# A change to a kernel

A Trainium2 kernel in Tile. Each change is traced through the code before it is run; then its result is given, and at the end why.

## The inputs

From the reference program:

~~~python
D_MODEL = 1024
BATCH = 1
SEQ = 2048
DEPTH = 1
N_MIXERS = 2
N_HEADS = 16
HEAD_DIM = D_MODEL // N_HEADS
KV_LATENT = D_MODEL // 4
IDX_HEADS = 8
IDX_DIM = 64
TOPK_MAX = 256
Q_BLOCK = 128
POOL_WINDOWS = (2, 4, 8, 16)
POOL_GROUPS = len(POOL_WINDOWS)
POOL_GROUP_DIM = D_MODEL // POOL_GROUPS
D_FF = -(-(8 * D_MODEL) // (3 * 256)) * 256
Q_COLS = N_HEADS * HEAD_DIM
QIDX_COLS = IDX_HEADS * IDX_DIM
A_IN_DIM = Q_COLS + KV_LATENT + QIDX_COLS + IDX_DIM + IDX_HEADS
N_A_LAYERS = (DEPTH + N_MIXERS - 1) // N_MIXERS
N_B_LAYERS = DEPTH // N_MIXERS
DEEPNORM_ALPHA = (2 * DEPTH) ** 0.25
DEEPNORM_BETA = (8 * DEPTH) ** -0.25
LN_EPS = 1e-5
RMS_EPS = 1e-6
kernel_name = 'hybrid_dsa_pool_deepnorm'
_drawn_inputs = setup_inputs
def setup_inputs(seed: int = 0) -> dict:
    key = jax.random.key(seed)
    ks = jax.random.split(key, 17)
    nrm = jax.random.normal
    f32 = jnp.float32
    d = D_MODEL
    return {
        'x': nrm(ks[0], (BATCH, SEQ, d), f32),
        'a_w_in': nrm(ks[1], (N_A_LAYERS, d, A_IN_DIM), f32) * d ** -0.5,
        'a_w_uk': nrm(ks[2], (N_A_LAYERS, N_HEADS, KV_LATENT, HEAD_DIM), f32) * KV_LATENT ** -0.5,
        'a_w_uv': nrm(ks[3], (N_A_LAYERS, N_HEADS, KV_LATENT, HEAD_DIM), f32) * KV_LATENT ** -0.5,
        'a_kv_norm_g': 1.0 + 0.02 * nrm(ks[4], (N_A_LAYERS, KV_LATENT), f32),
        'a_w_o': nrm(ks[5], (N_A_LAYERS, Q_COLS, d), f32) * (Q_COLS ** -0.5) * DEEPNORM_BETA,
        'b_w_in': nrm(ks[6], (N_B_LAYERS, d, d), f32) * d ** -0.5,
        'b_w_grp': nrm(ks[7], (N_B_LAYERS, POOL_GROUPS, POOL_GROUP_DIM, POOL_GROUP_DIM), f32) * POOL_GROUP_DIM ** -0.5,
        'b_scale': 1.0 + 0.1 * nrm(ks[8], (N_B_LAYERS, d), f32),
        'b_w_o': nrm(ks[9], (N_B_LAYERS, d, d), f32) * (d ** -0.5) * DEEPNORM_BETA,
        'f_w_gu': nrm(ks[10], (DEPTH, d, 2 * D_FF), f32) * d ** -0.5,
        'f_w_down': nrm(ks[11], (DEPTH, D_FF, d), f32) * (D_FF ** -0.5) * DEEPNORM_BETA,
        'ln_mix_g': 1.0 + 0.02 * nrm(ks[12], (DEPTH, d), f32),
        'ln_mix_b': 0.02 * nrm(ks[13], (DEPTH, d), f32),
        'ln_ffn_g': 1.0 + 0.02 * nrm(ks[14], (DEPTH, d), f32),
        'ln_ffn_b': 0.02 * nrm(ks[15], (DEPTH, d), f32),
    }
def setup_inputs(seed=0):
    import zlib
    import numpy as np
    out = dict(_drawn_inputs(seed))
    spreads = {}
    factors = {'a_kv_norm_g': 8.0,
     'ln_mix_g': 2.771,
     'ln_ffn_g': 8.252,
     'ln_ffn_b': 8.229,
     'ln_mix_b': 6.164}
    for name, (base, spread) in spreads.items():
        noise = np.random.default_rng([zlib.crc32(name.encode()), seed]).standard_normal(out[name].shape)
        drawn = base * np.exp(spread * noise) if base else spread * noise
        out[name] = jnp.asarray(drawn.astype(out[name].dtype))
    for name, factor in factors.items():
        out[name] = (out[name] * factor).astype(out[name].dtype)
    return out
~~~

## The kernel

This version passes the check below. Parts that the changes do not touch are left out, as marked.

~~~python
import itertools
import math
from contextlib import ExitStack
import numpy as np
import concourse.bass as bass
import concourse.tile as tile
from concourse import mybir
from concourse.masks import make_identity
F32 = mybir.dt.float32
F32R = mybir.dt.float32r
F16 = mybir.dt.float16
BF16 = mybir.dt.bfloat16
I32 = mybir.dt.int32
U16 = mybir.dt.uint16
AF = mybir.ActivationFunctionType
ALU = mybir.AluOpType
AX = mybir.AxisListType
PSUM = bass.MemoryType.PSUM
DRAM = bass.MemoryType.DRAM
P = 128
D = 1024
T = 2048
KT = D // P
H = 16
HD = 64
NPAIR = H // 2
C = 256
IH = 8
TOPK = 256
DFF = 2816
NFF = DFF // P
NB = T // P
QUART = 512
NQUART = T // QUART
BPQ = QUART // P
ALPHA = 2.0 ** 0.25
NEG = -1.0e30
OFF_Q, OFF_C, OFF_QI, OFF_KI, OFF_WI = 0, 1024, 1280, 1792, 1856
WCOLS = 1056
XB = 8
NHI, NLO = 2, 3
ORDER = "i0 w0 k0 h0 i1 k1 i2 k2 i3 k3 h3 h2 h1".split()
BITS = {0: [(2, 3)], 1: [(4, 5), (6, 7)], 2: [(8, 9), (10, 11)], 3: [(12, 13), (14, 15)]}
SIGNS = {0: [], 1: [], 2: [], 3: []}
def chunks(n):
    assert n <= 1024 and n != 640
    return [(0, n)] if n <= 512 else [(0, 512), (512, n - 512)]
def wide(n):
    if n == 640:
        c = 384
    elif n <= 1024:
        return [(0, n)]
    else:
        c = {1152: 768, 1280: 768, 1408: 896, 1536: 768, 1664: 768, 1792: 896}.get(n, 1024)
    return [(0, c), (c, n - c)]
def trunk(tc, x, w_in, w_uk, w_uv, kv_g, w_o, w_gu, w_down, lm_g, lm_b, lf_g, lf_b, out, stop=99):
    nc = tc.nc
    store = nc.scalar
    es = ExitStack()
    cst = es.enter_context(tc.tile_pool(name="cst", bufs=1))
    dram = es.enter_context(tc.tile_pool(name="dram", bufs=1, space=DRAM))
    class Banks:
        def __init__(self, name, **tags):
            self.tags = tags
            self.name = name
        def __enter__(self):
            self.cm = tc.tile_pool(name=self.name, bufs=1, space=PSUM, reuse_waits="tile")
            self.pool = self.cm.__enter__()
            return self
        def __exit__(self, *a):
            return self.cm.__exit__(*a)
        def __call__(self, tag):
            n, w = self.tags[tag]
            return self.pool.tile([P, 512 * w], F32, name=tag, tag=tag, bufs=n)
    ident = cst.tile([P, P], F32, name="ident")
    make_identity(nc, ident)
    phalf = cst.tile([P, 1], F32, name="phalf")
    nc.vector.memset(phalf, -0.5)
    one = cst.tile([P, 1], F32, name="one")
    nc.vector.memset(one, 1.0)
    qis = dram.tile([2, IH * HD, T], F32, name="qis")
    qs = dram.tile([NPAIR, 2, P, T], F32, name="qs")
    ks = dram.tile([NPAIR, 2, P, T], F32, name="ks")
    vs = dram.tile([T, D], F32, name="vs")
    os_ = dram.tile([NPAIR, P, T], F32, name="os_")
    hs = dram.tile([T, D], F32, name="hs")
    ht = [dram.tile([KT, P, QUART], F32, name=f"ht{q}") for q in range(NQUART)]
    gs = dram.tile([NFF, P, T], F32, name="gs")
    wkv = dram.tile([4, 2, P, D], F32, name="wkv")
    xs = dram.tile([NQUART, KT, 2, P, QUART], F32, name="xs")
    def f(ap):
        return ap.bitcast(F32)
    def split_lo(lo, src, hi, eng=None):
        (eng or nc.vector).tensor_tensor(out=lo, in0=src, in1=f(hi), op=ALU.subtract)
    def rsqrt_small(pool, var, eps, scale, tag):
        v, y, t, z = (pool.tile([P, 1], F32, name=tag + c, tag=tag + c, bufs=3) for c in "vytz")
        nc.vector.tensor_scalar(out=v, in0=var, scalar1=scale, scalar2=eps, op0=ALU.mult, op1=ALU.add)
        nc.gpsimd.tensor_tensor(out=y, in0=v, in1=phalf, op=ALU.pow)
        nc.vector.tensor_tensor(out=t, in0=y, in1=y, op=ALU.mult)
        nc.vector.tensor_tensor(out=t, in0=t, in1=v, op=ALU.mult)
        nc.vector.tensor_scalar(out=t, in0=t, scalar1=-0.5, scalar2=1.5, op0=ALU.mult, op1=ALU.add)
        nc.vector.tensor_tensor(out=z, in0=t, in1=y, op=ALU.mult)
        return z
    def wview(t, dims):
        n = int(np.prod(dims))
        pat = {2: "p (a b) -> p a b", 3: "p (a b c) -> p a b c"}[len(dims)]
        return t[:, :n].rearrange(pat, **dict(zip("abc", dims)))
    def load_split(pool, tag, dims, loads, nraw=2, nhi=NHI, nlo=NLO, cols=WCOLS):
        raw = pool.tile([P, cols], F32, name=tag + "raw", tag=tag + "raw", bufs=nraw)
        hi = pool.tile([P, cols], F32R, name=tag + "hi", tag=tag + "hi", bufs=nhi)
        lo = pool.tile([P, cols], F32R, name=tag + "lo", tag=tag + "lo", bufs=nlo)
        n = int(np.prod(dims))
        for fn, src in loads:
            nc.sync.dma_start(out=fn(wview(raw, dims)), in_=src)
        nc.gpsimd.tensor_scalar(out=hi[:, :n], in0=raw[:, :n], scalar1=1.0, scalar2=1.0, op0=ALU.mult, op1=ALU.mult)
        split_lo(lo[:, :n], raw[:, :n], hi[:, :n], nc.gpsimd)
        return wview(hi, dims), wview(lo, dims)
    def transposed(pool, bk, tag, src, t0, bufs, natbufs=2, nat=None, spill=None):
        his, los = [], []
        for kt in range(KT):
# ... lines 121 to 125 left out
            else:
                xt = pool.tile([P, BPQ, P], F32, name=tag + "n", tag=tag + "n", bufs=natbufs)
# ... lines 128 to 132 left out
            hi = pool.tile([P, QUART], F32R, name=tag + "h", tag=tag + "h", bufs=bufs)
            lo = pool.tile([P, QUART], F32R, name=tag + "l", tag=tag + "l", bufs=bufs)
# ... lines 135 to 142 left out
    def reloaded(pool, tag, src, bufs):
        his, los = [], []
        for kt in range(KT):
            hi = pool.tile([P, QUART], F32R, name=tag + "h", tag=tag + "h", bufs=bufs)
            lo = pool.tile([P, QUART], F32R, name=tag + "l", tag=tag + "l", bufs=bufs)
            nc.sync.dma_start(out=f(hi), in_=src[kt, 0])
            nc.sync.dma_start(out=f(lo), in_=src[kt, 1])
            his.append(hi)
            los.append(lo)
        return his, los
    def mm3(o, terms):
        n = len(terms)
        for i, (lh, ll, rh, rl) in enumerate(terms):
            nc.tensor.matmul(o, lhsT=lh, rhs=rh, start=(i == 0), stop=False)
            nc.tensor.matmul(o, lhsT=lh, rhs=rl, start=False, stop=False)
            nc.tensor.matmul(o, lhsT=ll, rhs=rh, start=False, stop=(i == n - 1))
    w3 = w_in.rearrange("(kt p) c -> p kt c", p=P)
    class at:
        def __init__(self, p):
            self.new = p
        def __enter__(self):
            self.p = tc.cur_priority
            tc.cur_priority = self.new
        def __exit__(self, *a):
            tc.cur_priority = self.p
    def later():
        return at(tc.cur_priority + 1000000)
    mark = {}
    def kv_weights():
        for i, w in enumerate((w_uk, w_uv)):
            u3 = w.rearrange("h (kt p) d -> p kt h d", p=P)
            for g in range(2):
                raw, hi, lo = S[7 + g][:, :D], S[9][:, :D].bitcast(F32R), S[10][:, :D].bitcast(F32R)
                for k in range(2):
                    nc.sync.dma_start(out=wview(raw, (2, 8, HD))[:, k], in_=u3[:, k, 8 * g:8 * g + 8, :])
                nc.scalar.copy(hi, raw)
                split_lo(lo, raw, hi)
                store.dma_start(out=wkv[2 * i + g, 0], in_=f(hi))
                store.dma_start(out=wkv[2 * i + g, 1], in_=f(lo))
    def kv_load(pp, i):
        hi = pp.tile([P, WCOLS], F32R, name="whi", tag="whi", bufs=NHI)
        lo = pp.tile([P, WCOLS], F32R, name="wlo", tag="wlo", bufs=NLO)
        nc.sync.dma_start(out=f(hi)[:, :D], in_=wkv[i, 0])
        nc.sync.dma_start(out=f(lo)[:, :D], in_=wkv[i, 1])
        return wview(hi, (2, 8, HD)), wview(lo, (2, 8, HD))
    def evac(pp, o, scale, dst, tok):
        raw = pp.tile([P, QUART], F32, name="evr", tag="evr", bufs=2)
        hi = pp.tile([P, QUART], F32R, name="evh", tag="evh", bufs=2)
        lo = pp.tile([P, QUART], F32R, name="evl", tag="evl", bufs=2)
        nc.scalar.activation(raw, o, AF.Copy, scale=scale)
        nc.scalar.copy(hi, raw)
        nc.gpsimd.tensor_tensor(out=lo, in0=raw, in1=f(hi), op=ALU.subtract)
        store.dma_start(out=dst[0, :, tok], in_=f(hi))
        store.dma_start(out=dst[1, :, tok], in_=f(lo))
    def proj_tile(pp, bk, xx, loads):
        xh, xl = xx
        wh, wl = load_split(pp, "w", (KT, P), loads)
        o = bk("mm")
        mm3(o, [(wh[:, k, :], wl[:, k, :], xh[k], xl[k]) for k in range(KT)])
        return o
    def index_part(pp, bk, st, t):
        t0 = t * QUART
# ... lines 205 to 211 left out
        kh = pp.tile([P, QUART], F32R, name="kh", tag="evh", bufs=2)
# ... lines 213 to 222 left out
        cth = pp.tile([P, 2, QUART], F32R, name="cth")
        ctl = pp.tile([P, 2, QUART], F32R, name="ctl")
        st["ct"] = cth, ctl
        for a in range(BPQ):
# ... lines 227 to 231 left out
            sq = pp.tile([P, C], F32, name="sq", tag="cn", bufs=2)
            ss = pp.tile([P, 1], F32, name="ss", tag="ss", bufs=4)
            nc.scalar.activation(sq, cb[:, :C], AF.Square, accum_out=ss)
            rs = rsqrt_small(pp, ss, 1e-6, 1.0 / C, "rms")
            cn = pp.tile([P, C], F32, name="cn", tag="cn", bufs=2)
# ... lines 237 to 244 left out
    def scores(pp, bk, st, b):
        q0 = b * P
        wi = st["wi"][b]
        for h in range(IH):
            if h % 4 == 0:
                qd = pp.tile([P, 2, 4, P], F32R, name="qd", tag="qd", bufs=2)
# ... lines 251 to 254 left out
            for (w0, wn) in wide((b + 1) * P):
# ... lines 256 to 259 left out
                rl = pp.tile([P, 1024], F32, name="rl", tag="rl", bufs=2)
# ... lines 261 to 267 left out
        nc.gpsimd.affine_select(out=dg, in_=dg, pattern=[[-1, P]], compare_op=ALU.is_ge, fill=NEG, base=0, channel_multiplier=1)
    def heads_part(pp, bk, st, t, xx):
        t0 = t * QUART
        tok = slice(t0, t0 + QUART)
        if xx is None:
            xx = reloaded(pp, "x", xs[t], XB)
        for j in range(NPAIR):
            o = proj_tile(pp, bk, xx, [(lambda v: v, w3[:, :, j * P:(j + 1) * P])])
            evac(pp, o, 0.125, qs[j], tok)
    def kv_part(pp, bk, st, t):
        t0 = t * QUART
# ... lines 279 to 287 left out
        for g in range(2):
            wh, wl = kv_load(pp, 2 + g)
            for a in range(BPQ):
# ... lines 291 to 293 left out
                ve = pp.tile([P, 512], F32, name="ve", tag="evl", bufs=2)
                nc.scalar.copy(ve, o)
                store.dma_start(out=vs[t0 + a * P:t0 + (a + 1) * P, g * 512:(g + 1) * 512], in_=ve)
    def small(tk, tag, dt=F32, m=1, bufs=2):
        return tk.tile([P, m], dt, name=tag, tag=tag, bufs=bufs)
    def col(t, i):
        return t[:, i:i + 1]
    def topk_bits(tk, grp):
        n = len(grp)
        u = []
        for b in grp:
            L = (b + 1) * P
            v = tk.tile([P, T], BF16, name="v16", tag="v16", bufs=4)
# ... lines 307 to 309 left out
        ft = tk.tile([P, T], F32, name="ft", tag="ft", bufs=1)
        def count(data, thr):
            for i, b in enumerate(grp):
                L = (b + 1) * P
                nc.vector.tensor_scalar(out=ft.bitcast(data[i].dtype)[:, :L], in0=data[i][:, :L], scalar1=col(thr, i), scalar2=None,
                                        op0=ALU.is_ge, op1=ALU.add, accum_out=col(cnt, i))
# ... lines 316 to 334 left out
        lo = []
        for i, b in enumerate(grp):
            L = (b + 1) * P
            nc.vector.tensor_scalar(out=ft[:, :L], in0=S[b], scalar1=col(basef, i), scalar2=col(topf, i), op0=ALU.max, op1=ALU.min)
            v = tk.tile([P, T], U16, name="u16", tag="v16", bufs=4)
# ... lines 340 to 351 left out
    def topk_signs(tk, b):
        L = (b + 1) * P
        ps_ = tk.tile([P, T], BF16, name="sj", tag="v16", bufs=4)
        sm, g = small(tk, "ssum", bufs=4), small(tk, "sg", I32, bufs=4)
        nf = small(tk, "nf", I32, bufs=4)
        def signs(bias):
            nc.scalar.activation(ps_[:, :L], S[b], AF.Sign, bias=bias, accum_out=sm)
# ... lines 359 to 367 left out
        ft = tk.tile([P, T], F32, name="ft", tag="ft", bufs=1)
        fb, sgn, lo, hi, lo2, thr = (small(tk, "t" + k, I32) for k in ("fb", "sgn", "lo", "hi", "lo2", "thr"))
# ... lines 370 to 385 left out
    def select(tk, b, thr, ft):
        L = (b + 1) * P
        nthr, sgn, neq, r = (small(tk, "s" + k) for k in ("nthr", "sgn", "neq", "r"))
        nc.vector.tensor_scalar(out=nthr, in0=thr, scalar1=-1.0, scalar2=None, op0=ALU.mult)
        s = tk.tile([P, T], BF16, name="s", tag="v16", bufs=4)
        u = tk.tile([P, T], BF16, name="u", tag="v16", bufs=4)
# ... lines 392 to 399 left out
    def attention(ap, bk, qlo, nk, nsm):
        part = max(w for b in range(qlo // P, nk // P) for _, w in wide((b + 1) * P))
        pcopy = nc.scalar.copy if nk < T else nc.any.tensor_copy
        for j in range(NPAIR):
            mark["pair"] = tc.cur_priority
            kk = []
            for e in range(2):
                kt_ = ap.tile([P, nk], F32R, name="kk", tag="kk", bufs=4)
# ... lines 408 to 410 left out
            vv = ap.tile([P, nk // P, P], F32, name="vv", tag="vv", bufs=2)
            nc.sync.dma_start(out=vv, in_=vs[0:nk, j * P:(j + 1) * P].rearrange("(a p) c -> p a c", p=P))
            for g in range((nk - qlo) // 256):
# ... lines 414 to 416 left out
                su = ap.tile([P, 2, 2, 2], F32, name="su", tag="su", bufs=2)
                rsum = ap.tile([P, 4], F32, name="rsum", tag="rsum", bufs=2)
                for e in range(2):
                    slope = float(np.float32(2.0 ** (-8.0 * (2 * j + e + 1) / H)))
                    qd = ap.tile([P, 2, 256], F32R, name="aqd", tag="aqd", bufs=4)
                    for r in range(2):
                        nc.sync.dma_start(out=f(qd)[r * HD:(r + 1) * HD], in_=qs[j, :, e * HD:(e + 1) * HD, q0:q0 + 256].rearrange("c d t -> d c t"))
                    for i in range(2):
                        b = b0 + i
                        L = (b + 1) * P
                        mx = ap.tile([P, 2], F32, name="mx", tag="mx", bufs=4)
                        nm = ap.tile([P, 1], F32, name="nm", tag="nm", bufs=4)
                        ws = wide(L)
                        pr[e, i] = []
                        for wi_, (w0, wn) in enumerate(ws):
                            bh = ap.tile([P, part], F32, name="bh", tag="bh", bufs=3)
                            nc.gpsimd.tensor_scalar(out=bh[:, :wn], in0=S[b][:, w0:w0 + wn], scalar1=slope, scalar2=1.0, op0=ALU.mult, op1=ALU.mult)
                            sm = ap.tile([P, part], F32, name="sm", tag="sm", bufs=nsm)
# ... lines 435 to 453 left out
                def prob(e, i, kb):
                    for (w0, wn, sm) in pr[e, i]:
                        if w0 <= kb * P < w0 + wn:
                            return sm[:, kb * P - w0:(kb + 1) * P - w0]
                ob = bk("oc")
                for kb2 in range(0, b0 + 2, 2):
                    for e in range(2):
                        tp = bk("tp")
                        last = kb2 == b0
                        for k in range(2):
                            for i in range(2):
                                if last and k == 1 and i == 0:
                                    continue
                                at = (k * 2 + i) * P
                                nc.tensor.transpose(tp[:, at:at + P], prob(e, i, kb2 + k), ident)
                        pt = ap.tile([P, 512], F32, name="pt", tag="pt", bufs=6)
                        if last:
                            pcopy(pt[:, 0:256], tp[:, 0:256])
                            pcopy(pt[:, 384:512], tp[:, 384:512])
                        else:
                            pcopy(pt, tp)
                        for k in range(2):
                            kb = kb2 + k
                            lo_ = P if (last and k == 1) else 0
                            nc.tensor.matmul(ob[e * HD:(e + 1) * HD, lo_:256], lhsT=vv[:, kb, e * HD:(e + 1) * HD],
                                             rhs=pt[:, k * 256 + lo_:(k + 1) * 256], start=(kb == 0), stop=(kb == b0 + 1))
                rb = bk("tp")
                for i in range(2):
                    rr = ap.tile([P, 2, HD], F32, name="rr", tag="rr", bufs=2)
                    nc.vector.tensor_copy(rr, rsum[:, 2 * i:2 * i + 2].rearrange("p (e o) -> p e o", o=1).broadcast_to([P, 2, HD]))
                    nc.tensor.transpose(rb[:, i * P:(i + 1) * P], rr.rearrange("p e d -> p (e d)"), ident)
                rt = ap.tile([P, 256], F32, name="rt", tag="rt", bufs=2)
                nc.scalar.copy(rt, rb[:, :256])
                of = ap.tile([P, 256], F32, name="of", tag="of", bufs=2)
                nc.vector.tensor_tensor(out=of, in0=ob[:, :256], in1=rt, op=ALU.mult)
                store.dma_start(out=os_[j, :, q0:q0 + 256], in_=of)
    def ln_consts(pool, g, b, tag):
        gt = pool.tile([P, D], F32, name=tag + "g")
        bt = pool.tile([P, D], F32, name=tag + "b")
        nc.sync.dma_start(out=gt, in_=g[0:1, :].broadcast_to([P, D]))
        nc.sync.dma_start(out=bt, in_=b[0:1, :].broadcast_to([P, D]))
        return gt, bt
    def layer_norm(pool, parts, gt, bt, tag):
        st = pool.tile([P, 2, 6], F32, name=tag + "st", tag=tag + "st", bufs=2)
        w = D // len(parts)
        for k in range(2):
            c = k * 512 % w
            nc.vector.bn_stats(st[:, k, :], parts[k * 512 // w][:, c:c + 512])
        mv = pool.tile([P, 2], F32, name=tag + "mv", tag=tag + "mv", bufs=2)
        nc.vector.bn_aggr(mv, st.rearrange("p a b -> p (a b)"))
        rs = rsqrt_small(pool, mv[:, 1:2], 1e-5, 1.0, tag)
        nmr = pool.tile([P, 1], F32, name=tag + "nm", tag=tag + "nm", bufs=2)
        nc.vector.scalar_tensor_tensor(nmr, mv[:, 0:1], -1.0, rs, op0=ALU.mult, op1=ALU.mult)
        for i, r in enumerate(parts):
            cs = slice(i * w, (i + 1) * w)
            nc.scalar.activation(r, r, AF.Identity, bias=nmr, scale=rs)
            nc.vector.tensor_tensor(out=r, in0=r, in1=gt[:, cs], op=ALU.mult)
            (nc.vector if i else nc.gpsimd).tensor_tensor(out=r, in0=r, in1=bt[:, cs], op=ALU.add)
    WOE = 3
    NOT = 4
    def out_proj(fe, wp, bk):
        w3 = w_o.rearrange("(kt p) c -> p kt c", p=P)
        wo = {}
        def weights(k):
            if k < WOE:
                hi, lo = ([fe.tile([P, 512], F32R, name=t, tag=t, bufs=NWP) for n in range(2)] for t in ("wh", "wl"))
                raw = [fe.tile([P, 512], F32, name="hx", tag=f"hx{n}0", bufs=4) for n in range(2)]
                for n in range(2):
                    nc.sync.dma_start(out=raw[n], in_=w3[:, k, n * 512:(n + 1) * 512])
            else:
                raw = wp.tile([P, D], F32, name="wor", tag="wor", bufs=2)
                hi = wp.tile([P, D], F32R, name=f"woh{k}")
                lo = wp.tile([P, D], F32R, name=f"wol{k}")
                nc.sync.dma_start(out=raw, in_=w3[:, k, :])
                raw, hi, lo = ([t[:, :512], t[:, 512:]] for t in (raw, hi, lo))
            for n in range(2):
                nc.scalar.copy(hi[n], raw[n])
                split_lo(lo[n], raw[n], hi[n])
                wo[k, n] = hi[n], lo[n]
        def load(b):
            rows = slice(b * P, (b + 1) * P)
            if b == 0:
                both = fe.tile([P, KT, 2 * P], F32, name="wr", tag="wr", bufs=1).bitcast(F32R)
                oh, ol = both[:, :, :P], both[:, :, P:]
            else:
                oh = wp.tile([P, NPAIR, P], F32R, name="oth", tag="oth", bufs=NOT)
                ol = wp.tile([P, NPAIR, P], F32R, name="otl", tag="otl", bufs=NOT)
            for k in range(2):
                raw = fe.tile([P, 4, P], F32, name="hx", tag=f"hx{k}1", bufs=2)
                ks_ = slice(4 * k, 4 * k + 4)
                nc.sync.dma_start(out=raw, in_=os_[ks_, :, rows].rearrange("j p t -> p j t"))
                nc.scalar.copy(oh[:, ks_], raw)
                split_lo(ol[:, ks_], raw, oh[:, ks_], nc.gpsimd)
            return oh, ol
        def norm(b, os2):
            rows = slice(b * P, (b + 1) * P)
            r = [fe.tile([P, 512], F32, name="r", tag="cc", bufs=NCC) for n in range(2)]
            for n in range(2):
                cs = slice(n * 512, (n + 1) * 512)
                nc.sync.dma_start(out=r[n], in_=x[rows, cs])
                nc.vector.scalar_tensor_tensor(r[n], r[n], ALPHA, os2[n], op0=ALU.mult, op1=ALU.add)
            layer_norm(fe, r, gt, bt, "l1")
            for n in range(2):
                store.dma_start(out=hs[rows, n * 512:(n + 1) * 512], in_=r[n])
            return r
        def turn(b, r):
            for n in range(2):
                rt = fe.tile([P, 4, P], F32, name="rt", tag=f"u{n + 2}", bufs=1)
                tp = bk("tp")
                for k in range(4):
                    nc.tensor.transpose(tp[:, k * P:(k + 1) * P], r[n][:, k * P:(k + 1) * P], ident)
                nc.scalar.copy(rt, tp.rearrange("p (k t) -> p k t", k=4))
                store.dma_start(out=ht[b // BPQ][4 * n:4 * n + 4, :, b % BPQ * P:(b % BPQ + 1) * P].rearrange("k p t -> p k t"), in_=rt)
        gt = None
# ... lines 568 to 596 left out
    def token_parts(fe, fp, half):
        parts = [[None] * 4 for _ in range(7)]
        def put(i, kt, src):
            pool = fe if i < 2 else fp
            hi = pool.tile([P, QUART], F32R, name=f"ch{i}", tag=f"ch{i}", bufs=4)
            lo = pool.tile([P, QUART], F32R, name=f"cl{i}", tag=f"cl{i}", bufs=4)
            nc.scalar.copy(hi, src)
            split_lo(lo, src, hi, nc.gpsimd if kt % 2 else nc.vector)
            parts[i][kt] = hi, lo
        def sub(o, a, b):
            nc.vector.tensor_tensor(out=o, in0=a, in1=b, op=ALU.subtract)
        xs_ = {}
        def load(k, n, kt):
            v = fe.tile([P, QUART], F32, name="hx", tag=f"hx{k}{n}", bufs=2 if n else 4)
            nc.sync.dma_start(out=v, in_=ht[2 * half + n][4 * k + kt])
            xs_[k, n, kt] = v
        for k in range(2):
            for kt in range(4):
                load(k, 0, kt)
                put(k, kt, xs_[k, 0, kt])
        yield parts
        for pair in ((0, 1), (2, 3)):
            for k in range(2):
                for kt in pair:
                    load(k, 1, kt)
            for kt in pair:
                sub(xs_[0, 0, kt], xs_[0, 1, kt], xs_[0, 0, kt])
                put(5, kt, xs_[0, 0, kt])
                sub(xs_[0, 0, kt], xs_[1, 1, kt], xs_[0, 0, kt])
                put(2, kt, xs_[0, 0, kt])
            for kt in pair:
                sub(xs_[0, 1, kt], xs_[1, 1, kt], xs_[0, 1, kt])
                put(3, kt, xs_[0, 1, kt])
                sub(xs_[1, 0, kt], xs_[0, 0, kt], xs_[1, 0, kt])
                put(4, kt, xs_[1, 0, kt])
                put(6, kt, xs_[1, 1, kt])
    def weight_parts(fe, rp, src):
        raw = rp.tile([P, KT, 2 * P], F32, name="wr", tag="wr", bufs=1)
        nc.sync.dma_start(out=raw, in_=src)
        a11, a12, a21, a22 = (raw[:, 4 * k:4 * k + 4, m * P:(m + 1) * P] for m in range(2) for k in range(2))
        s1, s2, s3 = (fe.tile([P, 4, P], F32, name=f"s{i}", tag=f"s{i}", bufs=1) for i in range(1, 4))
        s4 = s1
        def tt(o, a, b, op):
            nc.vector.tensor_tensor(out=o, in0=a, in1=b, op=op)
        out_ = []
        for i, v in enumerate((a11, a12, s2, s3, a22, s1, s4)):
            if i == 2:
                tt(s1, a21, a22, ALU.add)
                tt(s2, s1, a11, ALU.subtract)
            elif i == 3:
                tt(s3, a11, a21, ALU.subtract)
            elif i == 6:
                tt(s4, a12, s2, ALU.subtract)
            hi, lo = (fe.tile([P, 512], F32R, name=t, tag=t, bufs=NWP).rearrange("p (k c) -> p k c", k=4) for t in ("wh", "wl"))
            nc.scalar.copy(hi, v)
            split_lo(lo, v, hi, nc.gpsimd)
            out_.append((hi, lo))
        return out_
    def products(fe, fp, bk, wp_, hp, done, between):
        def prod(i):
            o = bk("mm")
            mm3(o, [(wp_[i][0][:, kt, :], wp_[i][1][:, kt, :], hp[i][kt][0], hp[i][kt][1]) for kt in range(4)])
            return o
        def tmp(tag, bufs):
            return fe.tile([P, QUART], F32, name=tag, tag=tag, bufs=bufs)
        def tt(o, a, b, op=ALU.add):
            nc.vector.tensor_tensor(out=o, in0=a, in1=b, op=op)
            return o
        u1 = tmp("u1", 1)
        nc.scalar.copy(u1, prod(0))
        done(0, 0, tt(tmp("cc", NCC), prod(1), u1))
        for _ in between:
            pass
        u2 = tt(tmp("u2", 1), prod(2), u1)
        u3 = tt(tmp("u3", 1), prod(3), u2)
        done(1, 0, tt(tmp("cc", NCC), u3, prod(4), ALU.subtract))
        p5 = prod(5)
        done(1, 1, tt(tmp("cc", NCC), p5, u3))
        u4 = tt(u2, p5, u2)
        done(0, 1, tt(tmp("cc", NCC), prod(6), u4))
    NWP = 7
    NCC = 6
    def gate_up(fe, fp, bk, before):
        g3 = w_gu.rearrange("(kt p) c -> p kt c", p=P)
        for half in range(2):
            t0 = half * (T // 2)
            more = token_parts(fe, fp, half)
            hp = next(more)
            if half == 0:
                more = itertools.chain(before, more)
            for q in range(NFF // 2):
                c0 = 2 * q * P
                sil = {}
                def gate(m, n, c):
                    nc.scalar.activation(c, c, AF.Silu)
                    sil[m, n] = c
                def up(m, n, c):
                    nc.vector.tensor_tensor(out=c, in0=c, in1=sil[m, n], op=ALU.mult)
                    store.dma_start(out=gs[2 * q + m, :, t0 + n * QUART:t0 + (n + 1) * QUART], in_=c)
                products(fe, fp, bk, weight_parts(fe, fe, g3[:, :, c0:c0 + 2 * P]), hp, gate, more)
                products(fe, fp, bk, weight_parts(fe, fp, g3[:, :, DFF + c0:DFF + c0 + 2 * P]), hp, up, more)
    NWDR = 3
    GROUPS = [[8, 8], [4, 4, 4, 2, 1, 1]]
    def down(dp, bk):
        gt, bt = ln_consts(dp, lf_g, lf_b, "lf")
        ya = [dp.tile([P, 512], F32, name=f"ya{b}") for b in range(NB)]
        for n in range(2):
            cs = slice(n * 512, (n + 1) * 512)
            wd = []
            b0 = 0
            for gi, nb in enumerate(GROUPS[n]):
                nt = nb * P
                jn = {8: 1, 4: 2, 2: 2, 1: 2}[nb]
                os__ = [bk("mm" if i < 6 else "tp") for i in range(nb)]
                for j0 in range(0, NFF, jn):
                    if gi == 0:
                        for j in range(j0, j0 + jn):
                            wh = dp.tile([P, 512], F32R, name="wdh", tag="wdh", bufs=24)
                            wl = dp.tile([P, 512], F32R, name="wdl", tag="wdl", bufs=24)
                            wr = dp.tile([P, 512], F32, name="wdr", tag="wdr", bufs=NWDR)
                            nc.sync.dma_start(out=wr, in_=w_down[j * P:(j + 1) * P, cs])
                            nc.gpsimd.tensor_scalar(out=wh, in0=wr, scalar1=1.0, scalar2=1.0, op0=ALU.mult, op1=ALU.mult)
                            split_lo(wl, wr, wh, nc.gpsimd)
                            wd.append((wh, wl))
                    gh = dp.tile([P, T // 2], F32R, name="gh", tag="gh", bufs=3)
                    gl = dp.tile([P, T // 2], F32R, name="gl", tag="gl", bufs=3)
                    gr = dp.tile([P, T // 2], F32, name="gr", tag="gr", bufs=2)
                    v = lambda t_: t_[:, :jn * nt].rearrange("p (j t) -> p j t", j=jn)
                    nc.sync.dma_start(out=v(gr), in_=gs[j0:j0 + jn, :, b0 * P:b0 * P + nt].rearrange("j p t -> p j t"))
                    nc.scalar.copy(gh[:, :jn * nt], gr[:, :jn * nt])
                    split_lo(gl[:, :jn * nt], gr[:, :jn * nt], gh[:, :jn * nt])
                    for jj in range(jn):
                        j = j0 + jj
                        wh, wl = wd[j]
                        for i, o in enumerate(os__):
                            at = slice(jj * nt + i * P, jj * nt + (i + 1) * P)
                            nc.tensor.matmul(o, lhsT=gh[:, at], rhs=wh, start=(j == 0), stop=False)
                            nc.tensor.matmul(o, lhsT=gh[:, at], rhs=wl, start=False, stop=False)
                            nc.tensor.matmul(o, lhsT=gl[:, at], rhs=wh, start=False, stop=(j == NFF - 1))
                for i, o in enumerate(os__):
                    b = b0 + i
                    rows = slice(b * P, (b + 1) * P)
                    r = ya[b] if n == 0 else dp.tile([P, 512], F32, name="yb", tag="yb", bufs=3)
                    nc.sync.dma_start(out=r, in_=hs[rows, cs])
                    nc.vector.scalar_tensor_tensor(r, r, ALPHA, o, op0=ALU.mult, op1=ALU.add)
                    if n == 1:
                        layer_norm(dp, [ya[b], r], gt, bt, "l2")
                        store.dma_start(out=out[rows, 0:512], in_=ya[b])
                        store.dma_start(out=out[rows, 512:D], in_=r)
                b0 += nb
    with tc.tile_pool(name="sbp", bufs=1, reuse_waits="tile") as sbp:
        S = {b: sbp.tile([P, (b + 1) * P], F32, name=f"S{b}") for b in range(8, 12)}
        kd = sbp.tile([P, T], F16, name="kd")
        S.update({b: sbp.tile([P, (b + 1) * P], F32, name=f"S{b}") for b in range(12, NB)})
        with later():
            kdi = S[NB - 5].bitcast(I32)
            for k in range(2):
                nc.gpsimd.iota(kdi[:, :T // 2], pattern=[[1, T // 2]], base=k * T // 2 - (T - P), channel_multiplier=-1)
                nc.vector.tensor_copy(kd[:, k * T // 2:(k + 1) * T // 2], kdi[:, :T // 2])
        with tc.tile_pool(name="tk", bufs=1, reuse_waits="tile") as tk:
            with tc.tile_pool(name="s0p", bufs=1, reuse_waits="tile") as s0p:
                S.update({b: s0p.tile([P, (b + 1) * P], F32, name=f"S{b}") for b in range(8)})
                with later():
                    for b in range(2):
                        o0 = T - P - b * P
                        L = (b + 1) * P
                        nc.vector.tensor_copy(S[b], kd[:, o0:o0 + L])
                        dg = S[b][:, b * P:L]
                        nc.gpsimd.affine_select(out=dg, in_=dg, pattern=[[-1, P]], compare_op=ALU.is_ge, fill=NEG, base=0, channel_multiplier=1)
                with tc.tile_pool(name="pp", bufs=1, reuse_waits="tile") as pp, Banks("psp", mm=(2, 1), sc=(2, 2), tp=(2, 1)) as bk:
                    st = {"gb": pp.tile([P, C], F32, name="gb"), "kst": pp.tile([P, T], F32R, name="kst"),
                          "wi": [pp.tile([P, IH], F32, name=f"wi{b}") for b in range(NB)]}
                    nc.sync.dma_start(out=st["gb"], in_=kv_g[0:1, :].broadcast_to([P, C]))
                    done = {}
                    for what, t in ((o[0], int(o[1])) for o in ORDER):
                        if what == "i":
                            done[t] = index_part(pp, bk, st, t)
                            for b in range(max(2, t * BPQ), (t + 1) * BPQ):
                                scores(pp, bk, st, b)
                            with later():
                                for grp in BITS[t]:
                                    topk_bits(tk, grp)
# ... lines 779 to 782 left out
                        elif what == "k":
                            kv_part(pp, bk, st, t)
                        else:
                            heads_part(pp, bk, st, t, done[t] if t in (0, 3) else None)
                if stop > 1:
                    with tc.tile_pool(name="ap0", bufs=1, reuse_waits="tile") as ap, Banks("psa", mm=(2, 2), tp=(3, 1), oc=(1, 1)) as bk:
                        attention(ap, bk, 0, 1024, 10)
            if stop > 2:
                with tc.tile_pool(name="ap1", bufs=1, reuse_waits="tile") as ap, Banks("psb", mm=(2, 2), tp=(3, 1), oc=(1, 1)) as bk:
                    attention(ap, bk, 1024, 1536, 12)
        if stop > 3:
            with tc.tile_pool(name="ap2", bufs=1, reuse_waits="tile") as ap, Banks("psc", mm=(2, 2), tp=(3, 1), oc=(1, 1)) as bk:
                attention(ap, bk, 1536, 2048, 14)
    if stop > 4:
        with Banks("psf", mm=(6, 1), tp=(2, 1)) as bk:
            with tc.tile_pool(name="fe", bufs=1, reuse_waits="tile") as fe:
                with tc.tile_pool(name="wp", bufs=1, reuse_waits="tile") as wp:
                    wo_ = out_proj(fe, wp, bk)
                    next(wo_)
                if stop > 5:
                    with tc.tile_pool(name="fp", bufs=1, reuse_waits="tile") as fp:
                        gate_up(fe, fp, bk, wo_)
            if stop > 6:
                with tc.tile_pool(name="dp", bufs=1, reuse_waits="tile") as dp:
                    down(dp, bk)
    es.close()
_INS = ['x', 'a_w_in', 'a_w_uk', 'a_w_uv', 'a_kv_norm_g', 'a_w_o', 'f_w_gu', 'f_w_down', 'ln_mix_g', 'ln_mix_b', 'ln_ffn_g', 'ln_ffn_b']
def program(stop=99):
    import concourse.bacc as bacc
    nc = bacc.Bacc("TRN2", target_bir_lowering=False, num_devices=1)
    shapes = dict(x=(T, D), a_w_in=(D, 1864), a_w_uk=(H, C, HD), a_w_uv=(H, C, HD), a_kv_norm_g=(1, C), a_w_o=(D, D),
                  f_w_gu=(D, 2 * DFF), f_w_down=(DFF, D), ln_mix_g=(1, D), ln_mix_b=(1, D), ln_ffn_g=(1, D), ln_ffn_b=(1, D))
    aps = [nc.dram_tensor("in_" + k, shapes[k], F32, kind="ExternalInput").ap() for k in _INS]
    out = nc.dram_tensor("out_0", (T, D), F32, kind="ExternalOutput").ap()
    with tile.TileContext(nc, schedule_with_timeline_sim=True) as tc:
        trunk(tc, *aps, out, stop=stop)
    return nc, shapes
def kernel(**inputs):
    from concourse.bass_utils import run_bass_kernel_spmd
    nc, shapes = program()
    arrays = {"in_" + k: np.ascontiguousarray(inputs[k]).reshape(shapes[k]) for k in _INS}
    r = run_bass_kernel_spmd(nc, [arrays], core_ids=[0])
    return r.results[0]["out_0"].reshape(1, T, D)
~~~

## The check

Each version is built for the chip and then run in the instruction-level simulator with its race detector on. The run must end, and the outputs must be finite and agree with the reference within bounds. A version can fail by a data race, a semaphore race, a deadlock, NaN or inf, wrong values, a read of memory that it has not written, or a refusal by the build. The simulator fills memory that was never written with NaN and refuses most reads of bytes that still belong to an earlier tile. Tile gives a tile its slot at its first write; tiles of one tag take their slots in the order in which the code first writes them, while other ready work may be reordered; a deadlock over slots is found when the kernel is built.

## Change 1, to the kernel above

~~~diff
--- before.py
+++ after.py
@@ -85,7 +85,7 @@
     os_ = dram.tile([NPAIR, P, T], F32, name="os_")
     hs = dram.tile([T, D], F32, name="hs")
     ht = [dram.tile([KT, P, QUART], F32, name=f"ht{q}") for q in range(NQUART)]
-    gs = dram.tile([NFF, P, T], F32, name="gs")
+    gs = [dram.tile([NFF // 2, P, T // 2], F32, name=f"gs{i}") for i in range(7)]
     wkv = dram.tile([4, 2, P, D], F32, name="wkv")
     xs = dram.tile([NQUART, KT, 2, P, QUART], F32, name="xs")
     def f(ap):
@@ -493,12 +493,12 @@
         nc.sync.dma_start(out=gt, in_=g[0:1, :].broadcast_to([P, D]))
         nc.sync.dma_start(out=bt, in_=b[0:1, :].broadcast_to([P, D]))
         return gt, bt
-    def layer_norm(pool, parts, gt, bt, tag):
-        st = pool.tile([P, 2, 6], F32, name=tag + "st", tag=tag + "st", bufs=2)
-        w = D // len(parts)
-        for k in range(2):
-            c = k * 512 % w
-            nc.vector.bn_stats(st[:, k, :], parts[k * 512 // w][:, c:c + 512])
+    def layer_norm(pool, parts, gt, bt, tag, st=None, left=1):
+        w = D // 2
+        if st is None:
+            st = pool.tile([P, 2, 6], F32, name=tag + "st", tag=tag + "st", bufs=2)
+            nc.vector.bn_stats(st[:, 0, :], parts[0])
+        nc.vector.bn_stats(st[:, left, :], parts[left])
         mv = pool.tile([P, 2], F32, name=tag + "mv", tag=tag + "mv", bufs=2)
         nc.vector.bn_aggr(mv, st.rearrange("p a b -> p (a b)"))
         rs = rsqrt_small(pool, mv[:, 1:2], 1e-5, 1.0, tag)
@@ -517,16 +517,13 @@
         def weights(k):
             if k < WOE:
                 hi, lo = ([fe.tile([P, 512], F32R, name=t, tag=t, bufs=NWP) for n in range(2)] for t in ("wh", "wl"))
-                raw = [fe.tile([P, 512], F32, name="hx", tag=f"hx{n}0", bufs=4) for n in range(2)]
-                for n in range(2):
-                    nc.sync.dma_start(out=raw[n], in_=w3[:, k, n * 512:(n + 1) * 512])
             else:
-                raw = wp.tile([P, D], F32, name="wor", tag="wor", bufs=2)
                 hi = wp.tile([P, D], F32R, name=f"woh{k}")
                 lo = wp.tile([P, D], F32R, name=f"wol{k}")
-                nc.sync.dma_start(out=raw, in_=w3[:, k, :])
-                raw, hi, lo = ([t[:, :512], t[:, 512:]] for t in (raw, hi, lo))
+                hi, lo = ([t[:, :512], t[:, 512:]] for t in (hi, lo))
+            raw = [fe.tile([P, 512], F32, name="hx", tag=f"hx{n}0", bufs=4) for n in range(2)]
             for n in range(2):
+                nc.sync.dma_start(out=raw[n], in_=w3[:, k, n * 512:(n + 1) * 512])
                 nc.scalar.copy(hi[n], raw[n])
                 split_lo(lo[n], raw[n], hi[n])
                 wo[k, n] = hi[n], lo[n]
@@ -675,75 +672,168 @@
         u4 = tt(u2, p5, u2)
         done(0, 1, tt(tmp("cc", NCC), prod(6), u4))
     NWP = 7
-    NCC = 6
+    NCC = 7
     def gate_up(fe, fp, bk, before):
         g3 = w_gu.rearrange("(kt p) c -> p kt c", p=P)
         for half in range(2):
-            t0 = half * (T // 2)
             more = token_parts(fe, fp, half)
             hp = next(more)
             if half == 0:
                 more = itertools.chain(before, more)
             for q in range(NFF // 2):
                 c0 = 2 * q * P
-                sil = {}
+                sil, g = {}, {}
                 def gate(m, n, c):
                     nc.scalar.activation(c, c, AF.Silu)
                     sil[m, n] = c
                 def up(m, n, c):
                     nc.vector.tensor_tensor(out=c, in0=c, in1=sil[m, n], op=ALU.mult)
-                    store.dma_start(out=gs[2 * q + m, :, t0 + n * QUART:t0 + (n + 1) * QUART], in_=c)
+                    g[m, n] = c
+                def keep(i, c):
+                    store.dma_start(out=gs[i][q, :, half * QUART:(half + 1) * QUART], in_=c)
                 products(fe, fp, bk, weight_parts(fe, fe, g3[:, :, c0:c0 + 2 * P]), hp, gate, more)
                 products(fe, fp, bk, weight_parts(fe, fp, g3[:, :, DFF + c0:DFF + c0 + 2 * P]), hp, up, more)
-    NWDR = 3
-    GROUPS = [[8, 8], [4, 4, 4, 2, 1, 1]]
-    def down(dp, bk):
+                s1, s2, s4 = (fe.tile([P, QUART], F32, name="cc", tag="cc", bufs=NCC) for _ in range(3))
+                for i, c in ((0, g[0, 0]), (1, g[1, 0]), (3, g[1, 1])):
+                    keep(i, c)
+                for i, o, a, b, op in ((4, s1, g[0, 1], g[1, 1], ALU.add), (6, g[0, 1], g[0, 0], g[0, 1], ALU.subtract),
+                                       (5, s2, s1, g[0, 0], ALU.subtract), (2, s4, g[1, 0], s2, ALU.subtract)):
+                    nc.gpsimd.tensor_tensor(out=o, in0=a, in1=b, op=op)
+                    keep(i, o)
+    LAST = [4, 2, 1, 1]
+    def down(fe, dp, bk):
+        NK = NFF // 2
+        NT = NB // 2
         gt, bt = ln_consts(dp, lf_g, lf_b, "lf")
-        ya = [dp.tile([P, 512], F32, name=f"ya{b}") for b in range(NB)]
-        for n in range(2):
-            cs = slice(n * 512, (n + 1) * 512)
-            wd = []
-            b0 = 0
-            for gi, nb in enumerate(GROUPS[n]):
-                nt = nb * P
-                jn = {8: 1, 4: 2, 2: 2, 1: 2}[nb]
-                os__ = [bk("mm" if i < 6 else "tp") for i in range(nb)]
-                for j0 in range(0, NFF, jn):
-                    if gi == 0:
-                        for j in range(j0, j0 + jn):
-                            wh = dp.tile([P, 512], F32R, name="wdh", tag="wdh", bufs=24)
-                            wl = dp.tile([P, 512], F32R, name="wdl", tag="wdl", bufs=24)
-                            wr = dp.tile([P, 512], F32, name="wdr", tag="wdr", bufs=NWDR)
-                            nc.sync.dma_start(out=wr, in_=w_down[j * P:(j + 1) * P, cs])
-                            nc.gpsimd.tensor_scalar(out=wh, in0=wr, scalar1=1.0, scalar2=1.0, op0=ALU.mult, op1=ALU.mult)
-                            split_lo(wl, wr, wh, nc.gpsimd)
-                            wd.append((wh, wl))
-                    gh = dp.tile([P, T // 2], F32R, name="gh", tag="gh", bufs=3)
-                    gl = dp.tile([P, T // 2], F32R, name="gl", tag="gl", bufs=3)
-                    gr = dp.tile([P, T // 2], F32, name="gr", tag="gr", bufs=2)
-                    v = lambda t_: t_[:, :jn * nt].rearrange("p (j t) -> p j t", j=jn)
-                    nc.sync.dma_start(out=v(gr), in_=gs[j0:j0 + jn, :, b0 * P:b0 * P + nt].rearrange("j p t -> p j t"))
-                    nc.scalar.copy(gh[:, :jn * nt], gr[:, :jn * nt])
-                    split_lo(gl[:, :jn * nt], gr[:, :jn * nt], gh[:, :jn * nt])
-                    for jj in range(jn):
-                        j = j0 + jj
-                        wh, wl = wd[j]
-                        for i, o in enumerate(os__):
-                            at = slice(jj * nt + i * P, jj * nt + (i + 1) * P)
-                            nc.tensor.matmul(o, lhsT=gh[:, at], rhs=wh, start=(j == 0), stop=False)
-                            nc.tensor.matmul(o, lhsT=gh[:, at], rhs=wl, start=False, stop=False)
-                            nc.tensor.matmul(o, lhsT=gl[:, at], rhs=wh, start=False, stop=(j == NFF - 1))
-                for i, o in enumerate(os__):
-                    b = b0 + i
-                    rows = slice(b * P, (b + 1) * P)
-                    r = ya[b] if n == 0 else dp.tile([P, 512], F32, name="yb", tag="yb", bufs=3)
-                    nc.sync.dma_start(out=r, in_=hs[rows, cs])
-                    nc.vector.scalar_tensor_tensor(r, r, ALPHA, o, op0=ALU.mult, op1=ALU.add)
-                    if n == 1:
-                        layer_norm(dp, [ya[b], r], gt, bt, "l2")
-                        store.dma_start(out=out[rows, 0:512], in_=ya[b])
-                        store.dma_start(out=out[rows, 512:D], in_=r)
-                b0 += nb
+        tag_u3 = ["s1", "s2", "s3", "u1", "u2", "u3"]
+        t1, b22, st = {}, {}, {}
+        def tile_(tag, bufs, dt=F32):
+            return fe.tile([P, 512], dt, name=tag, tag=tag, bufs=bufs)
+        def tt(o, a, b, op, eng=nc.vector):
+            eng.tensor_tensor(out=o, in0=a, in1=b, op=op)
+            return o
+        def quadrant(o, k, m, n):
+            nc.sync.dma_start(out=o, in_=w_down[(2 * k + m) * P:(2 * k + m + 1) * P, n * 512:(n + 1) * 512])
+            return o
+        def weights(i, k):
+            if i == 0:
+                return quadrant(tile_("hx01", 2), k, 0, 0)
+            if i == 1:
+                return quadrant(tile_("hx11", 2), k, 1, 0)
+            if i == 5:
+                b11, b12 = quadrant(tile_("hx01", 2), k, 0, 0), quadrant(tile_("hx11", 2), k, 0, 1)
+                b22[k] = quadrant(dp.tile([P, 512], F32, name=f"b22{k}"), k, 1, 1)
+                t1[k] = tt(dp.tile([P, 512], F32, name=f"t1{k}", tag=f"t1{k}"), b12, b11, ALU.subtract)
+                return tt(b12, b22[k], t1[k], ALU.subtract)
+            if i == 6:
+                b12 = quadrant(tile_("hx01", 2), k, 0, 1)
+                return tt(b12, b22[k], b12, ALU.subtract)
+            if i == 4:
+                return t1[k]
+            if i == 3:
+                b21, t2 = quadrant(tile_("hx01", 2), k, 1, 0), tt(tile_("hx11", 2), b22[k], t1[k], ALU.subtract)
+                return tt(t2, t2, b21, ALU.subtract)
+            return b22[k]
+        def split_weights(i, k):
+            w = weights(i, k)
+            if i == 2:
+                hi = dp.tile([P, 512], F32R, name=f"t1{k}", tag=f"t1{k}")
+                lo = tile_("wl", NWP, F32R) if k < NWP else tile_("wh", NWP, F32R)
+            else:
+                hi, lo = tile_("wh", NWP, F32R), tile_("wl", NWP, F32R)
+            nc.scalar.copy(hi, w)
+            split_lo(lo, w, hi, nc.gpsimd)
+            return hi, lo
+        def tokens(s, load, n=512):
+            raw = tile_(f"hx{s}0", 4)
+            hi, lo = tile_(f"ch{s}", 4, F32R), tile_(f"cl{s}", 4, F32R)
+            load(raw)
+            nc.scalar.copy(hi[:, :n], raw[:, :n])
+            split_lo(lo[:, :n], raw[:, :n], hi[:, :n], nc.gpsimd if s else nc.vector)
+            return hi, lo
+        def mm(o, g, w, start, stop):
+            nc.tensor.matmul(o, lhsT=g[0], rhs=w[0], start=start, stop=False)
+            nc.tensor.matmul(o, lhsT=g[0], rhs=w[1], start=False, stop=False)
+            nc.tensor.matmul(o, lhsT=g[1], rhs=w[0], start=False, stop=stop)
+        def banks(n):
+            return [bk("mm" if i < 6 else "tp") for i in range(n)]
+        def product(i):
+            os2 = banks(NT)
+            for k in range(NK):
+                w = split_weights(i, k)
+                for s in range(2):
+                    hi, lo = tokens(s, lambda raw: nc.sync.dma_start(out=raw, in_=gs[i][k, :, s * 512:(s + 1) * 512]))
+                    for c in range(4):
+                        cs = slice(c * P, (c + 1) * P)
+                        mm(os2[4 * s + c], (hi[:, cs], lo[:, cs]), w, k == 0, k == NK - 1)
+            return os2
+        def rows(half, i):
+            b = i + (i // BPQ + half) * BPQ
+            return slice(b * P, (b + 1) * P)
+        def residual(o, half, i, n):
+            r = dp.tile([P, 512], F32, name="hr", tag="hr", bufs=2)
+            nc.sync.dma_start(out=r, in_=hs[rows(half, i), n * 512:(n + 1) * 512])
+            nc.vector.scalar_tensor_tensor(o, r, ALPHA, o, op0=ALU.mult, op1=ALU.add)
+        def stats(half, i, y):
+            st[half, i] = dp.tile([P, 2, 6], F32, name=f"st{half}{i}")
+            nc.vector.bn_stats(st[half, i][:, half, :], y)
+        def finish(half, i, y0, y1):
+            layer_norm(dp, [y0, y1], gt, bt, "l2", st[half, i], 1 - half)
+            for n, y in enumerate((y0, y1)):
+                store.dma_start(out=out[rows(half, i), n * 512:(n + 1) * 512], in_=y)
+        p = product(0)
+        u = [dp.tile([P, 512], F32, name=f"du{i}") for i in range(NT)]
+        for i in range(NT):
+            nc.scalar.copy(u[i], p[i])
+        p = product(1)
+        c11 = [tt(tile_("cc", NCC) if i < NCC else dp.tile([P, 512], F32, name=f"dc{i}"), p[i], u[i], ALU.add) for i in range(NT)]
+        for i in range(NT):
+            residual(c11[i], 0, i, 0)
+            stats(0, i, c11[i])
+        p = product(5)
+        for i in range(NT):
+            tt(u[i], p[i], u[i], ALU.add)
+        p = product(6)
+        c21 = [tt(tile_(tag_u3[i], 1) if i < 6 else dp.tile([P, 512], F32, name=f"dv{i}"), p[i], u[i], ALU.add) for i in range(NT)]
+        p = product(4)
+        c22 = fe.tile([P, KT, 2 * P], F32, name="wr", tag="wr", bufs=1).rearrange("p (i k) c -> p i (k c)", i=4)
+        c22 = [c22[:, i] for i in range(4)] + [dp.tile([P, 512], F32, name=f"dw{i}") for i in range(4)]
+        for i in range(NT):
+            nc.scalar.copy(c22[i], p[i])
+            tt(u[i], p[i], u[i], ALU.add)
+        for i in range(NT):
+            tt(c22[i], c22[i], c21[i], ALU.add, nc.gpsimd)
+            residual(c22[i], 1, i, 1)
+            stats(1, i, c22[i])
+            residual(c21[i], 1, i, 0)
+            residual(u[i], 0, i, 1)
+        p = product(3)
+        for i in range(NT):
+            tt(c21[i], c21[i], p[i], ALU.subtract)
+        for i in range(NT):
+            finish(1, i, c21[i], c22[i])
+        w = []
+        i0 = 0
+        for nb in LAST:
+            p = banks(nb)
+            jn = 4 // nb
+            for k0 in range(0, NK, jn):
+                if nb == LAST[0]:
+                    w.append(split_weights(2, k0))
+                kn = min(jn, NK - k0)
+                def load(raw):
+                    nc.sync.dma_start(out=raw[:, :kn * nb * P].rearrange("p (k t) -> p k t", k=kn),
+                                      in_=gs[2][k0:k0 + kn, :, i0 * P:(i0 + nb) * P].rearrange("k p t -> p k t"))
+                hi, lo = tokens(k0 // jn % 2, load, kn * nb * P)
+                for k in range(k0, k0 + kn):
+                    for c in range(nb):
+                        cs = slice(((k - k0) * nb + c) * P, ((k - k0) * nb + c + 1) * P)
+                        mm(p[c], (hi[:, cs], lo[:, cs]), w[k], k == 0, k == NK - 1)
+            for c in range(nb):
+                i = i0 + c
+                tt(u[i], p[c], u[i], ALU.add)
+                finish(0, i, c11[i], u[i])
+            i0 += nb
     with tc.tile_pool(name="sbp", bufs=1, reuse_waits="tile") as sbp:
         S = {b: sbp.tile([P, (b + 1) * P], F32, name=f"S{b}") for b in range(8, 12)}
         kd = sbp.tile([P, T], F16, name="kd")
@@ -802,9 +892,9 @@
                 if stop > 5:
                     with tc.tile_pool(name="fp", bufs=1, reuse_waits="tile") as fp:
                         gate_up(fe, fp, bk, wo_)
-            if stop > 6:
-                with tc.tile_pool(name="dp", bufs=1, reuse_waits="tile") as dp:
-                    down(dp, bk)
+                if stop > 6:
+                    with tc.tile_pool(name="dp", bufs=1, reuse_waits="tile") as dp:
+                        down(fe, dp, bk)
     es.close()
 _INS = ['x', 'a_w_in', 'a_w_uk', 'a_w_uv', 'a_kv_norm_g', 'a_w_o', 'f_w_gu', 'f_w_down', 'ln_mix_g', 'ln_mix_b', 'ln_ffn_g', 'ln_ffn_b']
 def program(stop=99):
~~~

### Trace

1. The hunks in order.
- `gs` becomes seven DRAM tiles of [11, 128, 1024].
- `layer_norm` takes an optional `st` and `left`.
- `weights` in `out_proj` always loads `raw` through tags `hx00`, `hx10` (bufs 4); `wor` goes.
- `NCC` goes from 6 to 7. `gate_up` keeps `g[m, n]`, forms four GpSimd sums and differences in `cc` tiles, and stores seven parts.
- `down` becomes a seven-product Strassen-Winograd scheme on `fe` tags (`hx*`, `ch*`, `cl*`, `wh`, `wl`, `cc`, `s1`..`u3`, `wr`), `dp` tiles and banks `mm`(6), `tp`(2).
- `down` moves inside the `fe` pool.

2. `layer_norm`: with `st=None, left=1` both rows are written from `parts[0]`, `parts[1]`, each 512 wide. In `finish`, `stats` wrote row `half` and `left = 1 - half` writes the other. For half 0, `c11` gives row 0 and `parts[1] = u`. For half 1, `c22` gives row 1 and `parts[0] = c21`. Both rows exist before `bn_aggr`.

3. `out_proj.weights`: each `raw[n]` is read at once by `nc.scalar.copy` and `split_lo`, so the slot frees per k. The caller is partly left out (lines 568 to 596).

4. Does `cc` run out in `gate_up`? Count live tiles in one q.
- Gate call: four `cc` tiles, all held as `sil`. Live 4.
- Up (0,0): new tile, 5 live. `up` reads `sil[0,0]` for the last time, back to 4. Each of (1,0), (1,1), (0,1) likewise peaks at 5.
- After the up call four `g` tiles are live; `s1`, `s2`, `s4` make 7, equal to `NCC = 7`.
- Suppose slots are reused in strict turn. The q allocates 11 tiles, a1..a11. a8 (`g[0,1]`) takes a1's slot, `sil[0,0]`, freed. a9 (`s1`) takes `sil[1,0]`'s, a10 `sil[1,1]`'s, a11 `sil[0,1]`'s, all freed by the up multiplies. The next q's a1 takes `g[0,0]`'s slot, freed after the GpSimd ops.
- `before` runs in `between` of q=0 with one `sil` live; the slots there were six, now seven. No shortage.

5. Values stored. `g[m, n]` is ff block 2q+m, token quarter 2·half+n. Call A11=g00, A12=g10, A21=g01, A22=g11 (token n, k-half m).
- gs4 = S1 = A21+A22. gs6 = A11−A21 = S3, in place on `g[0,1]`, after `s1` read it. Tile orders that pair.
- gs5 = S1−A11 = S2. gs2 = A12−S2 = S4. gs0, gs1, gs3 = A11, A12, A22.
- Columns `half*512..`: both halves fill 0..1023 for q = 0..10, so every read of `gs[i]` in `down` has a writer. All operands are SBUF, legal for GpSimd.

6. Weights, B_mn = `quadrant(k, m, n)`, rows (2k+m)·128, largest 21·128+128 = 2816.
- i=0 B11, i=1 B21. i=5: T1 = B12−B11, returns T2 = B22−T1. i=6: B22−B12 = T3. i=4: T1. i=3: T2−B21 = T4. i=2: B22.
- Order 0,1,5,6,4,3,2, so `b22`, `t1` are written at i=5 before use.

7. Combination. u=M0; c11=M1+M0. u+=M5 (U2). c21=M6+U2 (U3). c22=M4+U3. u=U2+M4 (U4). c21−=M3=A22·T4. u+=S4·B22. These are Winograd's C11, C22, C21, C12. In the residual loop `c22 += c21` precedes `residual(c21[i], 1, i, 0)`, so c22 gets the clean U3. Each of the four outputs takes one residual with the matching (half, n).

8. Rows. Tile i = 4s+c covers gs columns of half s, so quarter 2s+n. `rows(half, i)`: i=0, half 0 gives b=0; i=5, half 0 gives 5+4=9 (quarter 2, block 1); i=7, half 1 gives 15; i=2, half 1 gives 6 (quarter 1, block 2). All match.

9. Slots in `down`.
- `c11`: seven `cc` tiles plus `dc7`, held to the end; no later `cc` request.
- `c21`: `s1`..`u3`, 2048 B each, as the earlier [P,4,P] tiles. `c22` uses `wr`, 8192 B viewed as 4×512, with contiguous (k c).
- i=2: `hi` takes tag `t1{k}`, freed after product 3. `lo` takes 7 `wl` for k<7 and 4 `wh` for k=7..10, all held; limits are 7 and 7.
- i=5 and i=3 use one `hx01` and one `hx11` each, bufs 2. The returned tile is freed by `split_lo`.

10. PSUM. `product` takes all 8 banks. `banks(n)` allocates a tile per group, each with `start` at k=0 on the first matmul alone. The next product's first write waits for the reads of `p[i]`, which need no bank. `tt(..., p[i], u[i])` has one PSUM input on VectorE. The GpSimd `tt` reads `c22`, `c21` in SBUF only.

11. LAST loop. nb=4: jn=1, k0=0..10 fills `w[0..10]`, width 512. nb=2: jn=2, last k0=10 has kn=1, width 256, and the copies use `:n` alone. nb=1: jn=4, k0=0,4,8, kn=4,4,3; i0=6, then 7; highest column 1024. The matmul slices stay within `kn*nb*P`. The closures `load` and `lambda raw` are called at once.

12. Space per partition, now that `dp` sits on `fe`.
- `fe`, printed tags: wh 7, wl 7, hx00 4, hx10 4, hx01 2, hx11 2, cc 7, u1..u3 3, s1..s3 3, ch0, cl0, ch1, cl1 16, wr 4 units: 59 × 2 KiB = 118 KiB. The l1 constants may add 8 KiB (their pool is left out): 126.
- `dp`: lfg, lfb 8; b22 22; t1 22; du 16; dc7 2; dv6, dv7 4; dw 8; hr 4: 86 KiB, plus small stats tiles.
- If the constants lie in `fe`, the total is 212 KiB, over 208 and above the Trainium skill's usable figure in "SBUF — State Buffer". If they lie in `wp`, it is 204 KiB = 208,896 B, plus `ident` 512 B, plus small tiles.

13. Which case holds? During `gate_up`, `fp` holds ch2..6 and cl2..6, 40 × 2 = 80 KiB, plus its `wr` 8 KiB: 88. The passing `fe` was 116 KiB, so 204 there; with the constants in `fe` it would be 212 and could not have passed at 208. So the printed totals put them outside `fe`, unless the limit is higher.
- New `gate_up`: 206 KiB = 210,944 B, + 512 = 211,456. The limit is about 212,800, leaving about 1,350 B. Small l1 tiles: st 2×64, mv 2, nm 2, v/y/t/z 12 slots of 32 B = 640 B, plus 64 for `phalf`, `one`: 704 B. It fits by about 650 B.
- New `down`: 209,408 + 704 + 16×64 (`st`) + 512 (l2 smalls) = 211,648 B. It fits by about 1.2 KiB.
- `wp` lost `wor` (8 KiB) while `fe` gained 2 KiB, so that phase shrinks.

14. Precision. The products keep the hi/lo split; the Winograd sums are fp32 and add modest rounding, of the kind `gate_up` carries.

15. Weighing. The algebra, the indices and the slot counts close. The riskiest new access is the held `w[k]` in `wl`/`wh`/`t1{k}`, closed by `lo = tile_("wl", ...) if k < NWP else tile_("wh", ...)`. The remaining risk is space, with a margin near 1 KiB and unseen tiles in `out_proj`; a build refusal would come first if padding is larger. The version should pass.

Verdict before the run: it passes the check (chance of passing: 72 in 100).

### Result

The version passed the check.

## Why change 1 passed

A near version read memory that it had not written, or went out of bounds:

~~~text
RuntimeError: Attempt to read data for sbuf tensor hx10_31166 (id: 6082) accessed memory that's potentially conflicting with
  - hx10_30886 (line 711, 
~~~

From that version to this one (the hunks that bear on the fault; 5 others are left out):

~~~diff
--- before.py
+++ after.py
@@ -745,10 +745,10 @@
             split_lo(lo, w, hi, nc.gpsimd)
             return hi, lo
-        def tokens(s, load):
+        def tokens(s, load, n=512):
             raw = tile_(f"hx{s}0", 4)
             hi, lo = tile_(f"ch{s}", 4, F32R), tile_(f"cl{s}", 4, F32R)
             load(raw)
-            nc.scalar.copy(hi, raw)
-            split_lo(lo, raw, hi)
+            nc.scalar.copy(hi[:, :n], raw[:, :n])
+            split_lo(lo[:, :n], raw[:, :n], hi[:, :n], nc.gpsimd if s else nc.vector)
             return hi, lo
         def mm(o, g, w, start, stop):
@@ -820,5 +825,5 @@
                     nc.sync.dma_start(out=raw[:, :kn * nb * P].rearrange("p (k t) -> p k t", k=kn),
                                       in_=gs[2][k0:k0 + kn, :, i0 * P:(i0 + nb) * P].rearrange("k p t -> p k t"))
-                hi, lo = tokens(k0 // jn % 2, load)
+                hi, lo = tokens(k0 // jn % 2, load, kn * nb * P)
                 for k in range(k0, k0 + kn):
                     for c in range(nb):
~~~

The easiest place to break is the `LAST` loop, where the DMA fills `raw[:, :kn * nb * P]` and the final trip of the nb=2 and nb=1 groups is short. With NK = 11 and nb=2, jn=2, the trip k0=10 has kn=1: 256 of 512 columns, and `k0 // jn % 2` = 5 % 2 = 1 selects tag `hx10`. With nb=1, jn=4, the trip k0=8 has kn=3: 384 columns, on `hx00`.

The deciding rule comes from the check: the simulator refuses most reads of bytes that still belong to an earlier tile. The passing version hands the width on with `tokens(k0 // jn % 2, load, kn * nb * P)` and reads only `raw[:, :n]`.

The near version called `tokens(k0 // jn % 2, load)` and ran `nc.scalar.copy(hi, raw)` over all 512 columns. Its message names `hx10_31166` against `hx10_30886`, two tiles of tag `hx10`. That fits the nb=2, k0=10 trip, the first short load: columns 256..511 likely still held the slot's earlier tile. The message does not name the trip. The loads in `product` fill all 512 columns, so the full-width read was sound there.

The matmul slices end at `kn * nb * P`, so the stale columns would likely not reach the output on a chip (not run).

The trace in hindsight. Step 11 decided it: it ran nb=2, k0=10, found width 256, and noted that the copies use `:n` alone, the lines the near version lacked. Step 15 ranked the held `w[k]` and space above that short load, which was the access that broke nearby. Step 3 rested on left-out lines. Steps 12 and 13 inferred the pool of the l1 constants from the passing total, and the margins of about 650 B and 1.2 KiB omit any tiles in the left-out part of `out_proj`. The result settles that both phases fit and that `cc`, `wl` and `wh` do not deadlock.

To carry over. When a loop's last trip loads fewer columns into a tile of a shared tag, compute that width and check that every copy or subtract on the tile is sliced to it, not only the matmuls.
